# A change to a kernel

A Trainium2 kernel in raw Bass. Each change is traced through the code before it is run; then its result is given, and at the end why.

## The inputs

From the reference program:

~~~python
D_MODEL = 1024
BATCH = 1
SEQ = 512
DEPTH = 2
GRID_W = 64
CTX_LEN = 256
N_GROUPS = 4
HEADS = 4
HEAD_DIM = D_MODEL // (N_GROUPS * HEADS)
MIX_WIDTH = N_GROUPS * HEADS * HEAD_DIM
NA_WIN_R = 8
NA_WIN_C = 16
MLA_Q_LORA = 3 * D_MODEL // 16
MLA_KV_LORA = D_MODEL // 8
MLA_NOPE = HEAD_DIM
MLA_ROPE = HEAD_DIM // 2
MLA_V = HEAD_DIM
SWA_HKV = 2
SWA_GROUP = HEADS // SWA_HKV
SWA_WINDOW = 128
DIFF_DH = HEAD_DIM // 2
D_FF = 4 * D_MODEL
BLK = 128
ROPE_BASE = 10000.0
EPS = 1e-6
NEG_INF = -1e30
IN_SIZES = (
    HEADS * HEAD_DIM, HEADS * HEAD_DIM, HEADS * HEAD_DIM,
    MLA_Q_LORA, MLA_KV_LORA, MLA_ROPE,
    HEADS * HEAD_DIM, SWA_HKV * HEAD_DIM, SWA_HKV * HEAD_DIM,
    HEADS * 2 * DIFF_DH, HEADS * 2 * DIFF_DH, HEADS * HEAD_DIM,
)
IN_COLS = sum(IN_SIZES)
kernel_name = 'hybrid_parallel_heads_dit_block'
_drawn_inputs = setup_inputs
def setup_inputs(seed: int = 0) -> dict:
    key = jax.random.key(seed)
    ks = jax.random.split(key, 21)
    f32 = jnp.float32
    def nrm(k, shape, scale):
        return jax.random.normal(k, shape, f32) * scale
    def gain(k, shape):
        return 1.0 + 0.05 * jax.random.normal(k, shape, f32)
    return {
        'x': nrm(ks[0], (BATCH, SEQ, D_MODEL), 1.0),
        'c': nrm(ks[1], (BATCH, D_MODEL), 1.0),
        'ctx': nrm(ks[2], (BATCH, CTX_LEN, D_MODEL), 1.0),
        'c_ctx': nrm(ks[3], (D_MODEL,), 1.0),
        'w_ada': nrm(ks[4], (DEPTH, D_MODEL, 6 * D_MODEL), 0.5 * D_MODEL ** -0.5),
        'b_ada': nrm(ks[5], (DEPTH, 6 * D_MODEL), 0.02),
        'norm_attn_g': gain(ks[6], (DEPTH, D_MODEL)),
        'w_in': nrm(ks[7], (DEPTH, D_MODEL, IN_COLS), D_MODEL ** -0.5),
        'na_rpb': nrm(ks[8], (DEPTH, HEADS, 2 * NA_WIN_R - 1, 2 * NA_WIN_C - 1), 0.1),
        'mla_q_norm_g': gain(ks[9], (DEPTH, MLA_Q_LORA)),
        'mla_w_uq': nrm(ks[10], (DEPTH, MLA_Q_LORA, HEADS * (MLA_NOPE + MLA_ROPE)), MLA_Q_LORA ** -0.5),
        'mla_kv_norm_g': gain(ks[11], (DEPTH, MLA_KV_LORA)),
        'mla_w_ukv': nrm(ks[12], (DEPTH, MLA_KV_LORA, HEADS * (MLA_NOPE + MLA_V)), MLA_KV_LORA ** -0.5),
        'swa_sink': nrm(ks[13], (DEPTH, HEADS), 0.5),
        'diff_lambda': nrm(ks[14], (DEPTH, 4, DIFF_DH), 0.1),
        'diff_norm_g': gain(ks[15], (DEPTH, HEAD_DIM)),
        'w_out': nrm(ks[16], (DEPTH, MIX_WIDTH, D_MODEL), MIX_WIDTH ** -0.5),
        'norm_mlp_g': gain(ks[17], (DEPTH, D_MODEL)),
        'w_up': nrm(ks[18], (DEPTH, D_MODEL, D_FF), D_MODEL ** -0.5),
        'w_down': nrm(ks[19], (DEPTH, D_FF, D_MODEL), D_FF ** -0.5),
        'final_norm_g': gain(ks[20], (D_MODEL,)),
    }
def setup_inputs(seed=0):
    import zlib
    import numpy as np
    out = dict(_drawn_inputs(seed))
    spreads = {}
    factors = {'norm_attn_g': 7.021,
     'na_rpb': 8.0,
     'mla_q_norm_g': 8.0,
     'mla_w_uq': 2.81,
     'mla_kv_norm_g': 8.0,
     'swa_sink': 8.0,
     'diff_lambda': 3.496,
     'diff_norm_g': 7.517}
    for name, (base, spread) in spreads.items():
        noise = np.random.default_rng([zlib.crc32(name.encode()), seed]).standard_normal(out[name].shape)
        drawn = base * np.exp(spread * noise) if base else spread * noise
        out[name] = jnp.asarray(drawn.astype(out[name].dtype))
    for name, factor in factors.items():
        out[name] = (out[name] * factor).astype(out[name].dtype)
    return out
~~~

## The kernel

This version passes the check below. Parts that the changes do not touch are left out, as marked.

~~~python
from contextlib import ExitStack
import numpy as np
import concourse.bass as bass
from concourse import mybir
P = 128
D = 1024
KT = D // P
S, C = 512, 256
TOK = S + C
DEPTH = 2
HEADS, DH = 4, 64
GRID_W = 64
NA_COLS = 16
QLORA, KVLORA, ROPE = 192, 128, 32
NCHUNK = 32
NQ = 4
CPQ = NCHUNK // NQ
NADA = 6 * KT
EPS = 1e-6
NEG = -1e30
LOWEST = -3.0e38
ROPE_BASE = 10000.0
LAM_INIT = [0.8 - 0.6 * float(np.exp(-0.3 * l)) for l in range(DEPTH)]
GROUPS = "ACBD"
TILES = {
# ... lines 26 to 31 left out
NIN = 19
MIX0 = {"A": 0, "B": 2, "C": 4, "D": 6}
SCALE = {"A": DH ** -0.5, "B": (DH + ROPE) ** -0.5, "C": DH ** -0.5, "D": (DH // 2) ** -0.5}
V_BADA, V_GATTN, V_GMLP, V_GQ, V_GKV, V_DNG, V_SINK, V_LAM = 0, 48, 56, 64, 66, 67, 68, 72
V_LEN = 72 + 128
M_ID, M_ONES, M_BONES, M_P64, M_P32, M_REP, M_RROT = range(7)
RAW, WR, ZR, PR = 3, 3, 3, 4
LAG = 2
F32 = mybir.dt.float32
F32R = mybir.dt.float32r
ALU = mybir.AluOpType
ACT = mybir.ActivationFunctionType
AXX = mybir.AxisListType.X
def segs(width):
    return [(0, S)] + ([(S, C)] if width > S else [])
class Step:
    def __init__(self, kind=None, acc=None, b=None, br=None, c=None, col=None, comps=None, done=None, first=None,
                 g=None, gin=None, h=None, hb=None, hi=None, hs=None, i=None, j=None, job=None, jobs=None, kt=None,
                 l=None, last=None, lo=None, loc=None, m=None, mix=None, mul=None, n=None, pieces=None, qlo=None,
                 qp=None, qt=None, relu=None, slot=None, sq=None, std=None, su=None, sum=None, t=None, tiles=None,
                 tr=None, tu=None, u2=None, un=None, units=None, us=None, uses=None, what=None, which=None, width=None,
                 wl=None, wq=None, x=None, z=None, zd=None):
        self.kind = kind
        self.acc = acc
# ... lines 56 to 60 left out
        self.done = done
# ... lines 62 to 72 left out
        self.kt = kt
# ... lines 74 to 93 left out
        self.tr = tr
        self.tu = tu
# ... lines 96 to 101 left out
        self.which = which
# ... lines 103 to 108 left out
class Plan:
    def __init__(self):
        self.n = {}
        self.raw = []
        self.raw_free = []
        self.big_free = []
        self.t_free = []
        self.o_free = []
        self.z_free = [[] for _ in range(ZR)]
        self.nz = 0
        self.steps = []
        self.build()
    def tick(self, name):
        self.n[name] = self.n.get(name, 0) + 1
        return self.n[name]
    def add(self, kind, **kw):
        s = Step(kind=kind, **kw)
        self.steps.append(s)
        return s
    def big(self):
        self.big_free.append(None)
        return len(self.big_free) - 1, self.tick("big_ready")
    def tbank(self):
        self.t_free.append(None)
        return len(self.t_free) - 1, self.tick("t_ready")
    def wblock(self, name, l, idx):
        i = self.tick("split_done")
        self.raw.append((name, l, idx))
        self.raw_free.append(("split_done", i))
        return Step(n=len(self.raw) - 1, i=i)
    def hilo(self):
        return self.tick("hi_done"), self.tick("lo_done")
    def ada(self, l, count):
        for _ in range(count):
            j = self.ada_next[l]
            if j >= NADA:
                return
            self.ada_next[l] += 1
            tu, tr = self.tbank()
            self.raw.append(("ada", l, j))
            self.raw_free.append(("t_ready", tr))
            done = self.tick("ada_done")
            self.t_free[tu] = ("ada_done", done)
            self.ada_at[l, j] = done
            self.add("ada", l=l, j=j, n=len(self.raw) - 1, tu=tu, tr=tr, done=done)
    def ssq(self, m, width):
        a = self.tick("sq_done")
        d = self.tick("acc_done") if m else None
        self.add("ssq", m=m, width=width, sq=a, acc=d)
    def norm(self, l, which, width):
        su, br = self.big()
        std = self.tick("std_done")
        self.big_free[su] = ("std_done", std)
        sq, acc = self.n["sq_done"], self.n["acc_done"]
        hs = []
        for _ in range(KT):
            if which == "final":
                hs.append(self.tick("y_done"))
            else:
                t = self.tick("t_done")
                hs.append((t, *self.hilo()))
        self.h_at = hs
        self.z_free = [[] for _ in range(ZR)]
        self.add("norm", l=l, which=which, width=width, su=su, br=br, std=std, acc=acc, hs=hs)
    def zslot(self):
        z = self.nz % ZR
        self.nz += 1
        w, self.z_free[z] = self.z_free[z], []
        return z, w
    def inproj(self, l, g):
        self.nz = 0
        self.gin += {"A": 0, "C": 2, "B": 3, "D": 0}[g]
        post = []
        for j, (what, slot) in enumerate(TILES[g]):
            width = S if (l == DEPTH - 1 and what in ("q", "qr", "cq")) else TOK
            b = self.wblock("in", l, TILE0[g] + j)
            su, br = self.big()
            b.end = br
# ... lines 187 to 190 left out
            else:
                st.z, st.zwait = self.zslot()
                st.zd = self.tick("z_done")
                self.big_free[su] = ("z_done", st.zd)
            if l == 0:
                self.ada(0, 2)
            for p in post:
                self.post(*p)
            post = [(l, g, what, slot, width, st)] if what in ("v", "qr", "kr") else []
        for p in post:
            self.post(*p)
        if g == "B":
            self.bprep(l)
    def post(self, l, g, what, slot, width, src):
        if what == "v":
            pieces = []
            for kt, n in ((0, 4), (4, 2)):
                tu, tr = self.tbank()
                hi, lo = self.hilo()
                self.t_free[tu] = ("lo_done", lo)
                pieces.append(Step(kt=kt, n=n, tu=tu, tr=tr, hi=hi, lo=lo))
            self.z_free[src.z] = [("t_ready", pieces[-1].tr)]
            self.add("vpost", slot=slot, z=src.z, zd=src.zd, pieces=pieces)
        else:
            tu, tr = self.tbank()
            mul = self.tick("rope_done")
            rs = self.tick("rope_done")
            hi, lo = self.hilo()
            self.t_free[tu] = ("rope_done", mul)
            self.z_free[src.z] = [("lo_done", lo)]
            self.add("rope", g=g, gin=self.gin, slot=slot, z=src.z, zd=src.zd, width=width, tu=tu, tr=tr, mul=mul, sum=rs, hi=hi, lo=lo)
    def bprep(self, l):
        wq = S if l == DEPTH - 1 else TOK
        s = self.add("bprep", l=l, gin=self.gin, wq=wq, zd=self.n["z_done"])
        s.sq = [self.tick("sq_done") for _ in range(3)]
        s.ssq_q, s.ssq_kv = self.big(), self.big()
        s.std = [self.tick("std_done") for _ in range(2)]
        self.big_free[s.ssq_q[0]] = ("std_done", s.std[0])
        self.big_free[s.ssq_kv[0]] = ("std_done", s.std[1])
        s.cn = [self.tick("cn_done") for _ in range(2)]
        s.rep, s.krot = self.big(), self.tbank()
        s.krope = self.tick("rope_done")
        self.big_free[s.rep[0]] = ("rope_done", s.krope)
        self.t_free[s.krot[0]] = ("rope_done", s.krope)
        s.khl = self.hilo()
        s.q = []
        for _ in range(2):
            u = self.big()
            hl = self.hilo()
            self.big_free[u[0]] = ("lo_done", hl[1])
            s.q.append((u, hl))
        s.qr = self.big()
        s.qz = self.tick("z_done")
        self.big_free[s.qr[0]] = ("z_done", s.qz)
        s.k = []
        for _ in range(2):
            u = self.big()
            hl = self.hilo()
            self.big_free[u[0]] = ("lo_done", hl[1])
            s.k.append((u, hl))
        s.qrot = self.tbank()
        s.qmul = self.tick("rope_done")
        s.qrope = self.tick("rope_done")
        self.t_free[s.qrot[0]] = ("rope_done", s.qmul)
        s.qhl = self.hilo()
        s.v = []
        for _ in range(3):
            u = self.tbank()
            hl = self.hilo()
            self.t_free[u[0]] = ("lo_done", hl[1])
            s.v.append((u, hl))
    def attention(self, l, g):
# ... lines 263 to 283 left out
                        job.tiles.append((qt, loc)) if u.last else None
                jobs.append(job)
        st = self.add("attn", l=l, g=g, gin=self.gin, units=units, jobs=jobs, qlo=qlo, comps=comps)
        for i in range(len(units) + LAG + 1):
            if i < len(units):
                u = units[i]
                u.su, u.br = self.big()
# ... lines 291 to 316 left out
        st.end_o = self.n["o_ready"]
        st.end_sum = self.n["osum_done"]
# ... lines 319 to 327 left out
        st.mix = [self.tick("mix_done") for _ in range(2)]
        st.prev_out = self.last_out
        for z in range(ZR):
            self.z_free[z] = [("mix_done", st.mix[1])]
    def mlp(self, l):
        width = TOK if l < DEPTH - 1 else S
        for qd in range(NQ):
            us = []
            for c in range(CPQ):
                b = self.wblock("up", l, qd * CPQ + c)
                su, br = self.big()
                relu = self.tick("relu_done")
                self.big_free[su] = ("relu_done", relu)
                u2 = self.tick("u2_done")
                hi, lo = self.hilo()
                us.append(lo)
                b.end = br
                self.add("up", l=l, b=b, c=c, su=su, br=br, relu=relu, u2=u2, hi=hi, lo=lo, width=width, hs=self.h_at)
                if l + 1 < DEPTH:
                    self.ada(l + 1, 1)
            for m in range(KT):
                b = self.wblock("down", l, qd * KT + m)
                su, br = self.big()
                x = self.tick("x_done")
# ... lines 352 to 354 left out
                if qd == NQ - 1:
                    self.ssq(m, width)
                    self.steps[-1].after = x
                if l + 1 < DEPTH:
                    self.ada(l + 1, 1)
    def build(self):
        self.nu = 0
        self.gin = 0
        self.ada_next = [0] * DEPTH
        self.ada_at = {}
        self.last_out = None
        for m in range(KT):
            self.ssq(m, TOK)
            self.steps[-1].after = None
        self.ada(0, 2 * KT)
        for l in range(DEPTH):
            self.norm(l, "attn", TOK)
            for g in GROUPS:
                self.inproj(l, g)
                self.attention(l, g)
                self.outproj(l, g)
            self.norm(l, "mlp", TOK if l < DEPTH - 1 else S)
            self.mlp(l)
        self.norm(DEPTH - 1, "final", S)
        blocks = [s.b for s in self.steps if s.kind in ("in", "out", "up", "down")]
        users = [s for s in self.steps if s.kind in ("in", "out", "up", "down")]
        for i, s in enumerate(users):
            s.ahead = blocks[0:3] if i == 0 else blocks[i + 2:i + 3]
            for b in s.ahead:
                b.before = blocks[b.i - 1 - WR].end if b.i > WR else 0
    def outproj(self, l, g):
        st = self.steps[-1]
        width = TOK if l < DEPTH - 1 else S
        for hb in range(2):
            b = self.wblock("out", l, MIX0[g] + hb)
            uses = []
            for mm in range(4):
                su, br = self.big()
                x = self.tick("x_done")
                self.big_free[su] = ("x_done", x)
                uses.append(Step(m=4 * hb + mm, su=su, br=br, x=x))
            b.end = uses[-1].br
            st.out_n = b.n
            self.add("out", l=l, g=g, b=b, hb=hb, uses=uses, width=width, mix=st.mix[1])
            if g == GROUPS[-1]:
                for u in uses:
                    self.ssq(u.m, width)
                    self.steps[-1].after = u.x
            self.last_out = uses[-1].br
def build_program(nc, xt, cvec, vecs, gfin, mats, rope, maskna, masksw, rpb, wuq, wukv,
                  w_ada, w_in, w_out, w_up, w_down, out):
    plan = Plan()
    dram = {"ada": w_ada, "in": w_in, "out": w_out, "up": w_up, "down": w_down}
    steps = plan.steps
    with ExitStack() as ctx:
        def sb(name, shape, dt=F32):
            return ctx.enter_context(nc.sbuf_tensor(name, shape, dt))
# ... lines 412 to 415 left out
        raw = sb("raw", [P, RAW, D])
        w_hi, w_lo = sb("w_hi", [P, WR, D], F32R), sb("w_lo", [P, WR, D], F32R)
        z = sb("z", [P, ZR, TOK])
        gs = sb("gs", [P, 2048])
        pb = sb("pb", [P, PR, TOK])
# ... lines 421 to 425 left out
        vec = sb("vec", [P, DEPTH, V_LEN])
        gf = sb("gf", [P, KT])
        cv, cs = sb("cv", [P, KT, 2]), sb("cs", [P, KT, 2])
        ada = sb("ada", [P, DEPTH, NADA, 2])
# ... lines 430 to 437 left out
        big = [ctx.enter_context(nc.psum_tensor(f"big{i}", [P, 1024], F32)) for i in range(2)]
        tb = [ctx.enter_context(nc.psum_tensor(f"tb{i}", [P, 512], F32)) for i in range(2)]
        ob = [ctx.enter_context(nc.psum_tensor(f"ob{i}", [P, 512], F32)) for i in range(2)]
        def semaphore(name):
            return ctx.enter_context(nc.semaphore(name))
        acc_done = semaphore("acc_done")
        ada_done = semaphore("ada_done")
        bias_done = semaphore("bias_done")
        big_ready = semaphore("big_ready")
        cexp_done = semaphore("cexp_done")
        cn_done = semaphore("cn_done")
        const_in = semaphore("const_in")
        diff_done = semaphore("diff_done")
        dve_step = semaphore("dve_step")
        exp_done = semaphore("exp_done")
        group_in = semaphore("group_in")
        half_done = semaphore("half_done")
        hi_done = semaphore("hi_done")
        hi_split = semaphore("hi_split")
        lam_dot = semaphore("lam_dot")
        lam_exp = semaphore("lam_exp")
        ln_done = semaphore("ln_done")
        lo_done = semaphore("lo_done")
        mix_done = semaphore("mix_done")
        mix_half = semaphore("mix_half")
        nmax_done = semaphore("nmax_done")
        o_ready = semaphore("o_ready")
        osum_done = semaphore("osum_done")
        pnorm_done = semaphore("pnorm_done")
        r_done = semaphore("r_done")
        relu_done = semaphore("relu_done")
        rope_done = semaphore("rope_done")
        silu_done = semaphore("silu_done")
        split_done = semaphore("split_done")
        sq_done = semaphore("sq_done")
        std_done = semaphore("std_done")
        t_done = semaphore("t_done")
        t_ready = semaphore("t_ready")
        u2_done = semaphore("u2_done")
        x_done = semaphore("x_done")
        x_in = semaphore("x_in")
        y_done = semaphore("y_done")
        z_done = semaphore("z_done")
        zeros_done = semaphore("zeros_done")
        raw_in = [semaphore(f"raw_in{i}") for i in range(RAW)]
        bias_in = [semaphore(f"bias_in{i}") for i in range(2)]
        out_done = [semaphore(f"out_done{i}") for i in range(PR)]
        sems = {"split_done": split_done, "t_ready": t_ready, "lo_done": lo_done, "z_done": z_done, "exp_done": exp_done,
                "bias_done": bias_done, "x_done": x_done, "relu_done": relu_done, "std_done": std_done,
                "rope_done": rope_done, "ada_done": ada_done, "mix_done": mix_done}
        block = ctx.enter_context(nc.Block())
        def big_free(use):
            name, value = plan.big_free[use - 2]
            return sems[name], value
        def t_free(use):
            name, value = plan.t_free[use - 2]
            return sems[name], value
        def qk(slot, part):
            return arena[:, 2 * slot + part, :]
        vals = arena[:, 12:16, :].rearrange("p a b -> p (a b)").rearrange(
            "p (t h s d) -> p t h s d", t=6, h=HEADS, s=2)
        def as32(ap):
            return ap.bitcast(F32)
        attns = [s for s in steps if s.kind == "attn"]
        group_no = {}
# ... lines 503 to 505 left out
        def _(sp):
            sp.dma_start(x[:, :, :], xt).then_inc(x_in, 16)
            for dst, src in ((vec[:, :, :], vecs), (gf[:, :], gfin), (cv[:, :, :], cvec),
                             (mt[:, :, :], mats), (mna[:, :], maskna)):
                sp.dma_start(dst, src).then_inc(const_in, 16)
            at = 0
            def blocks_until(n):
                nonlocal at
                while at < n:
                    name, l, idx = plan.raw[at]
                    if at >= RAW:
                        freed_by, value = plan.raw_free[at - RAW]
                        sp.wait_ge(sems[freed_by], value)
                    sp.dma_start(raw[:, at % RAW, :], dram[name][l, idx]).then_inc(raw_in[at % RAW], 16)
                    at += 1
            for s in steps:
                if s.kind == "in":
                    blocks_until(s.b.n + 1)
                    if s.first:
                        k = group_no[s.l, s.g]
                        if k:
                            sp.wait_ge(mix_done, attns[k - 1].mix[1])
                        if s.g == "A":
                            for h in range(2):
                                sp.dma_start(gs[:, h * 1024:(h + 1) * 1024], rpb[s.l, h]).then_inc(bias_in[h], 16)
                        if s.g == "C":
                            sp.dma_start(rt[:, :, :], rope[0]).then_inc(group_in, 16)
                            sp.dma_start(gs[:, 0:3 * P], masksw).then_inc(group_in, 16)
                        if s.g == "B":
                            sp.dma_start(rt[:, :, :], rope[1]).then_inc(group_in, 16)
                            sp.dma_start(gs[:, 0:768], wuq[s.l]).then_inc(group_in, 16)
                            sp.dma_start(gs[:, 768:1280], wukv[s.l]).then_inc(group_in, 16)
                if s.kind == "attn":
                    blocks_until(s.out_n + 1)
                if s.kind == "attn" and s.g == "A":
                    for h in range(2, HEADS):
                        sp.wait_ge(bias_done, max(u.bias[1] for u in s.units if u.h == h - 2 and u.biased))
                        sp.dma_start(gs[:, (h - 2) * 1024:(h - 1) * 1024], rpb[s.l, h]).then_inc(bias_in[h - 2], 16)
                if s.kind in ("ada",):
                    blocks_until(s.n + 1)
                if s.kind in ("out", "up", "down"):
                    blocks_until(s.b.n + 1)
                if s.kind == "norm" and s.which == "final":
                    for k in range(KT):
                        sp.wait_ge(y_done, s.hs[k])
                        sp.dma_start(out[:, k, :], pb[:, k % PR, 0:S]).then_inc(out_done[k % PR], 16)
            for k in range(PR):
                sp.wait_ge(out_done[k], 16 * (KT // PR))
        @block.gpsimd
        def _(pool):
            def split_lo(b):
                pool.wait_ge(hi_split, b.i)
                sl = (b.i - 1) % WR
                pool.tensor_tensor(w_lo[:, sl, :], raw[:, b.n % RAW, :], as32(w_hi[:, sl, :]), ALU.subtract).then_inc(split_done, 1)
# ... lines 560 to 577 left out
        def _(act):
            def hi_copy(dst, src, value):
                act.activation(dst, src, ACT.Copy).then_inc(hi_done, 1)
            def rope_hi(s_hi, s_sum, src, slot, width):
                act.wait_ge(rope_done, s_sum)
                hi_copy(qk(slot, 0)[:, 0:width], src, s_hi)
            def rsqrt(dst, tmp, total, n, value):
                act.activation(tmp, total, ACT.Ln, bias=eps[:, :], scale=1.0 / n).then_inc(ln_done, 1)
                act.wait_ge(ln_done, value)
                act.activation(dst, tmp, ACT.Exp, scale=-0.5).then_inc(std_done, 1)
            def split_hi(b):
                act.wait_ge(raw_in[b.n % RAW], 16 * (b.n // RAW + 1))
                if b.before:
                    act.wait_ge(big_ready, b.before)
                act.activation(w_hi[:, (b.i - 1) % WR, :], raw[:, b.n % RAW, :], ACT.Copy).then_inc(hi_split, 1)
# ... lines 593 to 596 left out
            for s in steps:
# ... lines 598 to 628 left out
                elif s.kind == "vpost":
                    for p in s.pieces:
                        act.wait_ge(t_ready, p.tr)
                        src = tb[p.tu % 2][:, 0:p.n * P].rearrange("p (t h d) -> p t h d", t=p.n, h=2)
                        hi_copy(vals[:, p.kt:p.kt + p.n, 2 * s.slot:2 * s.slot + 2, 0, :], src, p.hi)
                elif s.kind == "rope":
                    rope_hi(s.hi, s.sum, z[:, s.z, 0:s.width], s.slot, s.width)
                elif s.kind == "bprep":
                    act.wait_ge(z_done, s.zd)
                    act.activation(pb[:, 0, 0:s.wq], z[:, 0, 0:s.wq], ACT.Square).then_inc(sq_done, 1)
                    act.activation(pb[0:DH, 1, 0:s.wq], z[0:DH, 1, 0:s.wq], ACT.Square).then_inc(sq_done, 1)
                    act.activation(pb[:, 2, :], z[:, 2, :], ACT.Square).then_inc(sq_done, 1)
# ... lines 641 to 655 left out
                    for t, (u, hl) in enumerate(s.v):
                        act.wait_ge(t_ready, u[1])
                        hi_copy(vals[:, 2 * t:2 * t + 2, :, 0, :],
                                tb[u[0] % 2][:, :].rearrange("p (t h d) -> p t h d", t=2, h=HEADS), hl[0])
                elif s.kind == "attn":
                    sc = SCALE[s.g]
                    if s.g == "D":
                        act.wait_ge(lam_dot, 2 * s.l + 2)
                        act.activation(lam[:, 2:4], lam[:, 0:2], ACT.Exp).then_inc(lam_exp, 1)
                    for i in range(len(s.units) + LAG + 1):
# ... lines 666 to 713 left out
        def _(dve):
            steps_done = [0]
            def link(ins):
                steps_done[0] += 1
                ins.then_inc(dve_step, 1)
                dve.wait_ge(dve_step, steps_done[0])
            def lo_sub(dst, src, hi, value, hi_value):
                dve.wait_ge(hi_done, hi_value)
                dve.tensor_tensor(dst, src, as32(hi), ALU.subtract).then_inc(lo_done, 1)
            def low(s, k):
                shift = 0 if s.which == "attn" else 3 * KT
                dve.wait_ge(hi_done, s.hs[k][1])
                for v, (c0, n) in enumerate(segs(s.width)):
                    ins = dve.scalar_tensor_tensor(out=h_lo[:, k, c0:c0 + n], in0=pb[:, k % PR, c0:c0 + n],
                                                   scalar=ada[:, s.l, shift + k, v:v + 1],
                                                   in1=as32(h_hi[:, k, c0:c0 + n]), op0=ALU.add, op1=ALU.subtract)
                ins.then_inc(lo_done, 1)
            link(dve.memset(eps[:, :], EPS))
            dve.memset(zeros[:, :], 0.0).then_inc(zeros_done, 1)
# ... lines 733 to 736 left out
            link(dve.tensor_scalar(amul[:, :, :], amul[:, :, :], 1.0, None, ALU.add))
            link(dve.reciprocal(amul[:, :, :], amul[:, :, :]))
            dve.tensor_tensor(cs[:, :, :], cv[:, :, :], amul[:, :, :], ALU.mult).then_inc(silu_done, 1)
            n_bias = [0, 0]
            for s in steps:
                if s.kind == "ssq":
                    dve.wait_ge(sq_done, s.sq)
                    if s.m:
                        if s.m > 1:
                            dve.wait_ge(acc_done, s.acc - 1)
                        dve.tensor_tensor(z[:, 2, 0:s.width], z[:, 2, 0:s.width], z[:, s.m % 2, 0:s.width], ALU.add).then_inc(acc_done, 1)
                elif s.kind == "ada":
                    dve.wait_ge(t_ready, s.tr)
                    dve.tensor_scalar(ada[:, s.l, s.j, :], tb[s.tu % 2][:, 0:2], vec[:, s.l, V_BADA + s.j:V_BADA + s.j + 1],
                                           None, ALU.add).then_inc(ada_done, 1)
                elif s.kind == "norm":
                    dve.wait_ge(std_done, s.std)
                    if s.which != "final":
                        base = 0 if s.which == "attn" else 3 * KT
                        gcol = V_GATTN if s.which == "attn" else V_GMLP
                        dve.wait_ge(ada_done, plan.ada_at[s.l, base + 2 * KT - 1])
                        link(dve.scalar_tensor_tensor(out=amul[:, :, :], in0=ada[:, s.l, base + KT:base + 2 * KT, :], scalar=1.0,
                                                      in1=vec[:, s.l, gcol:gcol + KT].unsqueeze(2).broadcast_to([P, KT, 2]),
# ... lines 760 to 842 left out
                elif s.kind == "attn":
# ... lines 844 to 929 left out
                    if s.g == "D":
                        width = TOK if s.l < DEPTH - 1 else S
                        dve.wait_ge(osum_done, s.end_sum)
                        for t, d in enumerate(s.dn):
                            dve.wait_ge(std_done, d.std)
                            dve.scalar_tensor_tensor(out=z[:, t, 0:width], in0=z[:, t, 0:width], scalar=dgain[:, 0:1],
                                                          in1=pb[:, t, 0:width], op0=ALU.mult, op1=ALU.mult).then_inc(cn_done, 1)
                elif s.kind in ("out", "down"):
                    uses = s.uses if s.kind == "out" else [s]
                    gate = 2 * KT if s.kind == "out" else 5 * KT
                    if s.kind == "out":
                        dve.wait_ge(ada_done, plan.ada_at[s.l, gate + KT - 1])
                    for u in uses:
                        dve.wait_ge(big_ready, u.br)
                        if u.x > KT:
# ... lines 945 to 959 left out
        def _(pe):
            def mm(dst, lhs, rhs, start, stop):
                return pe.matmul(dst, lhs, rhs, start=start, stop=stop)
            def dense(dst, wsl, act_hi, act_lo, ks, wcols, width, need=None):
                n = len(ks)
                for i, k in enumerate(ks):
                    if need is not None:
                        pe.wait_ge(lo_done, need[i])
                    wc = wcols(k)
                    for p, (w, a) in enumerate(((w_hi, act_hi), (w_hi, act_lo), (w_lo, act_hi))):
                        for c0, m in segs(width):
                            ins = mm(dst[:, c0:c0 + m], w[:, wsl, wc:wc + P], a(k)[:, c0:c0 + m],
                                     i == 0 and p == 0, i == n - 1 and p == 2)
                return ins
            def plain(dst, terms, width):
                for c0, m in segs(width):
                    for i, (w, a) in enumerate(terms):
                        ins = mm(dst[:, c0:c0 + m], w, a[:, c0:c0 + m], i == 0, i == len(terms) - 1)
                return ins
            def mat(i):
                return mt[:, i, :]
# ... lines 981 to 1021 left out
            def operands(g, h, t):
                if g == "A":
                    return [(h // 2, 2 + h // 2, slice(DH * (h % 2), DH * (h % 2) + DH))]
                if g == "C":
                    return [(h % 2, 2, slice(DH * (h // 2), DH * (h // 2) + DH))]
                if g == "B":
                    return [(h // 2, 3 + h // 2, slice(DH * (h % 2), DH * (h % 2) + DH)),
                            (2, 5, slice(ROPE * h, ROPE * h + ROPE))]
                c = 2 * h + t
                return [(c // 4, 2 + c // 4, slice(32 * (c % 4), 32 * (c % 4) + 32))]
            def attn(s):
                pe.wait_ge(lo_done, s.qlo)
                for i in range(len(s.units) + LAG + 1):
# ... lines 1035 to 1062 left out
                    if 0 <= j < len(s.units) and s.units[j].last:
# ... lines 1064 to 1068 left out
                        for p in u.pieces:
                            if p.tu >= 2:
                                pe.wait_ge(*t_free(p.tu))
                            for n in range(p.n):
                                c = p.col + n * P
                                ins = pe.transpose(tb[p.tu % 2][:, n * P:(n + 1) * P], pb[:, u.un % PR, c:c + P], mat(M_ID))
                            ins.then_inc(t_ready, 1)
                if s.g == "D":
                    for t, d in enumerate(s.dn):
                        width = TOK if s.l < DEPTH - 1 else S
                        pe.wait_ge(sq_done, d.sq)
                        if d.su >= 2:
                            pe.wait_ge(*big_free(d.su))
                        plain(big[d.su % 2], [(mat(M_BONES), pb[:, t, :])], width).then_inc(big_ready, 1)
            pe.wait_ge(const_in, 16 * 5)
            pe.wait_ge(silu_done, 1)
            for s in steps:
                if s.kind == "ada":
                    pe.wait_ge(raw_in[s.n % RAW], 16 * (s.n // RAW + 1))
                    if s.tu >= 2:
                        pe.wait_ge(*t_free(s.tu))
                    for k in range(KT):
                        ins = mm(tb[s.tu % 2][:, 0:2], raw[:, s.n % RAW, k * P:(k + 1) * P], cs[:, k, :], k == 0, k == KT - 1)
                    ins.then_inc(t_ready, 1)
                elif s.kind == "norm":
                    pe.wait_ge(acc_done, s.acc)
                    if s.su >= 2:
                        pe.wait_ge(*big_free(s.su))
                    plain(big[s.su % 2], [(mat(M_ONES), z[:, 2, :])], s.width).then_inc(big_ready, 1)
                elif s.kind == "in":
                    pe.wait_ge(split_done, s.b.i)
                    if s.su >= 2:
                        pe.wait_ge(*big_free(s.su))
# ... lines 1102 to 1145 left out
def _matrices():
# ... lines 1147 to 1150 left out
    def rot(n):
        r = np.zeros((n, n), np.float32)
        for d in range(n // 2):
            r[d + n // 2, d] = -1.0
            r[d, d + n // 2] = 1.0
        return r
    m[:, M_P64] = np.kron(np.eye(2), rot(64))
    m[:, M_P32] = np.kron(np.eye(4), rot(32))
    m[DH:DH + ROPE, M_REP] = np.tile(np.eye(ROPE), (1, HEADS))
    m[DH:DH + ROPE, M_RROT] = np.tile(rot(ROPE), (1, HEADS))
    return m
def _rope_table(dim):
    nf = dim // 4
    freqs = (np.float32(ROPE_BASE) ** (-np.arange(nf, dtype=np.float32) / np.float32(nf))).astype(np.float32)
    t = np.arange(S)
    row, column = (t // GRID_W).astype(np.float32), (t % GRID_W).astype(np.float32)
    ang = np.concatenate([row[:, None] * freqs, column[:, None] * freqs], axis=1).astype(np.float32)
    f = np.arange(P) % (dim // 2)
    return np.stack([np.cos(ang)[:, f].T, np.sin(ang)[:, f].T], axis=1).astype(np.float32)
def _column_mask():
    qc = np.arange(P) % GRID_W
    c0 = np.clip(qc - NA_COLS // 2, 0, GRID_W - NA_COLS)[:, None]
    kc = np.arange(GRID_W)[None, :]
    return np.where((kc >= c0) & (kc < c0 + NA_COLS), 0.0, NEG).astype(np.float32)
def _window_mask():
    q, k = np.arange(P)[:, None], np.arange(P)[None, :]
    return np.concatenate([np.where(k >= q, 0.0, NEG), np.zeros((P, P)), np.where(k <= q, 0.0, NEG)], axis=1).astype(np.float32)
def _cols(v):
    return v.reshape(-1, P).T
# ... lines 1180 to 1192 left out
def _w_in_blocks(w):
    a, b, c, d = 0, 768, 1120, 1632
    order = list(range(a, a + 768))
    order += list(range(b, b + QLORA)) + list(range(b + 320, b + 352)) + [-1] * 32 + list(range(b + QLORA, b + 320))
    for h in (0, 2, 1, 3):
        order += list(range(c + DH * h, c + DH * (h + 1)))
    order += list(range(c + 256, c + 512)) + list(range(d, d + 768))
    padded = np.concatenate([w, np.zeros_like(w[:, :, :1])], axis=2)
    return np.ascontiguousarray(
        padded[:, :, order].reshape(DEPTH, KT, P, NIN, P).transpose(0, 3, 2, 1, 4)).reshape(DEPTH, NIN, P, D)
def _blocks(w, n):
    return np.ascontiguousarray(w.reshape(DEPTH, KT, P, n, P).transpose(0, 3, 2, 1, 4)).reshape(DEPTH, n, P, D)
def _rpb_windows(rpb):
    qc, kc = np.arange(GRID_W)[:, None], np.arange(GRID_W)[None, :]
    dc = np.clip(kc - qc + NA_COLS - 1, 0, 2 * NA_COLS - 2)
    win = rpb[:, :, :, dc].transpose(0, 1, 3, 2, 4)
    pad = np.zeros_like(win[:, :, :, :1])
    both = np.stack([np.concatenate([win, pad], axis=3), np.concatenate([pad, win], axis=3)], axis=2)
    return np.ascontiguousarray(both).reshape(DEPTH, HEADS, P, 1024)
def kernel(x, c, ctx, c_ctx, w_ada, b_ada, norm_attn_g, w_in, na_rpb, mla_q_norm_g, mla_w_uq, mla_kv_norm_g, mla_w_ukv,
# ... lines 1213 to 1227 left out
    arrays = {
# ... lines 1229 to 1237 left out
        "rpb": _rpb_windows(a["na_rpb"]),
        "wuq": uq.reshape(DEPTH, 2, P, 384).transpose(0, 2, 1, 3).reshape(DEPTH, P, 768),
        "wukv": a["mla_w_ukv"][:, :, kcols + vcols],
        "w_ada": _blocks(a["w_ada"], NADA),
        "w_in": _w_in_blocks(a["w_in"]),
        "w_out": wo.transpose(0, 1, 4, 3, 2, 5, 6).reshape(DEPTH, 8, P, D),
        "w_up": _blocks(a["w_up"], NCHUNK),
# ... lines 1245 to 1248 left out
    args = {k: nc.dram_tensor(k + "_dram", v.shape, F32, kind="ExternalInput").ap() for k, v in arrays.items()}
    out = nc.dram_tensor("out_dram", (P, KT, S), F32, kind="ExternalOutput").ap()
# ... lines 1251 to 1255 left out
~~~

## The check

Each version is built for the chip and then run in the instruction-level simulator with its race detector on. The run must end, and the outputs must be finite and agree with the reference within bounds. A version can fail by a data race, a semaphore race, a deadlock, NaN or inf, wrong values, a read of memory that it has not written, or a refusal by the build. The simulator fills memory that was never written with NaN and refuses most reads of bytes that still belong to an earlier tile. The race detector takes semaphore waits and drains, with what follows from them, as order. Queue order serves between TensorE's matmuls and transposes, except in the row-tile case below; on another engine it does not order a compute instruction's write after an earlier compute instruction's read, whatever the distance. It also counts as data races, when nothing orders them, two engines on one PSUM bank and 32-partition quadrant, reads included; two matmuls from different row tiles of one tiling mode into one bank and quadrant; and two Pool instructions in which different Q7 cores both read or both write the same 16 partitions, the cores being counted from each operand's start partition. A wait on an engine's compute instruction covers its earlier compute instructions. Most reads of SBUF or PSUM bytes last written under another tensor's name are refused, padding included.

## Change 1, to the kernel above

~~~diff
--- before.py
+++ after.py
@@ -16,6 +16,9 @@
 NQ = 4
 CPQ = NCHUNK // NQ
 NADA = 6 * KT
+ACOLS = 512
+AHC = 6 * D // ACOLS
+AKB = D // (2 * P)
 EPS = 1e-6
 NEG = -1e30
 LOWEST = -3.0e38
@@ -132,25 +135,38 @@
         self.t_free.append(None)
         return len(self.t_free) - 1, self.tick("t_ready")
     def wblock(self, name, l, idx):
-        i = self.tick("split_done")
-        self.raw.append((name, l, idx))
-        self.raw_free.append(("split_done", i))
-        return Step(n=len(self.raw) - 1, i=i)
+        b = Step(i=self.tick("split_done"))
+        b.source = (name, l, idx)
+        return b
     def hilo(self):
         return self.tick("hi_done"), self.tick("lo_done")
-    def ada(self, l, count):
+    def ada(self, l, count, where, double=False):
         for _ in range(count):
-            j = self.ada_next[l]
-            if j >= NADA:
+            i = self.ada_next[l]
+            if i >= AHC * AKB:
                 return
             self.ada_next[l] += 1
-            tu, tr = self.tbank()
-            self.raw.append(("ada", l, j))
-            self.raw_free.append(("t_ready", tr))
-            done = self.tick("ada_done")
-            self.t_free[tu] = ("ada_done", done)
-            self.ada_at[l, j] = done
-            self.add("ada", l=l, j=j, n=len(self.raw) - 1, tu=tu, tr=tr, done=done)
+            if not double:
+                self.ada_sum()
+            s = self.add("ada", l=l, i=i, j=i // AKB, kt=2 * (i % AKB))
+            s.where, s.par = where, (s.j % 2 if double else 1)
+            s.part = self.tick("ada_part")
+            s.lo_before = self.n.get("lo_done", 0)
+            if double:
+                self.ada_sum()
+            if i % AKB == AKB - 1:
+                self.ada_pending = s
+    def ada_sum(self):
+        s, self.ada_pending = self.ada_pending, None
+        if s is None:
+            return
+        tu, tr = self.tbank()
+        done = self.tick("ada_done")
+        self.t_free[tu] = ("ada_done", done)
+        for t in range(ACOLS // P):
+            self.ada_at[s.l, s.j * (ACOLS // P) + t] = done
+        a = self.add("adasum", l=s.l, j=s.j, tu=tu, tr=tr, done=done)
+        a.where, a.par, a.part = s.where, s.par, s.part
     def ssq(self, m, width):
         a = self.tick("sq_done")
         d = self.tick("acc_done") if m else None
@@ -180,6 +196,8 @@
         self.gin += {"A": 0, "C": 2, "B": 3, "D": 0}[g]
         post = []
         for j, (what, slot) in enumerate(TILES[g]):
+            if l == 0:
+                self.ada(0, {"A": (2, 2, 1, 1, 1, 1), "C": (1, 1, 1, 1), "B": (2, 1, 1), "D": (2, 2, 1, 1, 1, 1)}[g][j], "pb")
             width = S if (l == DEPTH - 1 and what in ("q", "qr", "cq")) else TOK
             b = self.wblock("in", l, TILE0[g] + j)
             su, br = self.big()
@@ -192,11 +210,10 @@
                 st.z, st.zwait = self.zslot()
                 st.zd = self.tick("z_done")
                 self.big_free[su] = ("z_done", st.zd)
-            if l == 0:
-                self.ada(0, 2)
             for p in post:
                 self.post(*p)
             post = [(l, g, what, slot, width, st)] if what in ("v", "qr", "kr") else []
+        self.ada_sum()
         for p in post:
             self.post(*p)
         if g == "B":
@@ -222,6 +239,7 @@
     def bprep(self, l):
         wq = S if l == DEPTH - 1 else TOK
         s = self.add("bprep", l=l, gin=self.gin, wq=wq, zd=self.n["z_done"])
+        s.ada_before = self.n["ada_done"]
         s.sq = [self.tick("sq_done") for _ in range(3)]
         s.ssq_q, s.ssq_kv = self.big(), self.big()
         s.std = [self.tick("std_done") for _ in range(2)]
@@ -284,6 +302,7 @@
                         job.tiles.append((qt, loc)) if u.last else None
                 jobs.append(job)
         st = self.add("attn", l=l, g=g, gin=self.gin, units=units, jobs=jobs, qlo=qlo, comps=comps)
+        st.ada_before = self.n["ada_done"]
         for i in range(len(units) + LAG + 1):
             if i < len(units):
                 u = units[i]
@@ -334,6 +353,8 @@
         for qd in range(NQ):
             us = []
             for c in range(CPQ):
+                if l + 1 < DEPTH:
+                    self.ada(*((l, 1, "gs") if qd == 0 else (l + 1, 1, "gs")))
                 b = self.wblock("up", l, qd * CPQ + c)
                 su, br = self.big()
                 relu = self.tick("relu_done")
@@ -343,9 +364,11 @@
                 us.append(lo)
                 b.end = br
                 self.add("up", l=l, b=b, c=c, su=su, br=br, relu=relu, u2=u2, hi=hi, lo=lo, width=width, hs=self.h_at)
+            if qd == 0:
+                self.ada_sum()
+            for m in range(KT):
                 if l + 1 < DEPTH:
-                    self.ada(l + 1, 1)
-            for m in range(KT):
+                    self.ada(l + 1, 1, "gs")
                 b = self.wblock("down", l, qd * KT + m)
                 su, br = self.big()
                 x = self.tick("x_done")
@@ -355,18 +378,19 @@
                 if qd == NQ - 1:
                     self.ssq(m, width)
                     self.steps[-1].after = x
-                if l + 1 < DEPTH:
-                    self.ada(l + 1, 1)
+        self.ada_sum()
     def build(self):
         self.nu = 0
         self.gin = 0
         self.ada_next = [0] * DEPTH
         self.ada_at = {}
+        self.ada_pending = None
         self.last_out = None
         for m in range(KT):
             self.ssq(m, TOK)
             self.steps[-1].after = None
-        self.ada(0, 2 * KT)
+        self.ada(0, 4 * AKB, "pb", double=True)
+        self.ada_sum()
         for l in range(DEPTH):
             self.norm(l, "attn", TOK)
             for g in GROUPS:
@@ -382,6 +406,16 @@
             s.ahead = blocks[0:3] if i == 0 else blocks[i + 2:i + 3]
             for b in s.ahead:
                 b.before = blocks[b.i - 1 - WR].end if b.i > WR else 0
+        for s in self.steps:
+            if s.kind == "ada":
+                s.n = len(self.raw)
+                self.raw.append(("ada", s.l, s.i))
+                self.raw_free.append(("ada_part", s.part))
+            for b in s.ahead if s.kind in ("in", "out", "up", "down") else []:
+                b.n = len(self.raw)
+                self.raw.append(b.source)
+                self.raw_free.append(("split_done", b.i))
+            s.loads = len(self.raw)
     def outproj(self, l, g):
         st = self.steps[-1]
         width = TOK if l < DEPTH - 1 else S
@@ -394,7 +428,6 @@
                 self.big_free[su] = ("x_done", x)
                 uses.append(Step(m=4 * hb + mm, su=su, br=br, x=x))
             b.end = uses[-1].br
-            st.out_n = b.n
             self.add("out", l=l, g=g, b=b, hb=hb, uses=uses, width=width, mix=st.mix[1])
             if g == GROUPS[-1]:
                 for u in uses:
@@ -442,6 +475,7 @@
             return ctx.enter_context(nc.semaphore(name))
         acc_done = semaphore("acc_done")
         ada_done = semaphore("ada_done")
+        ada_part = semaphore("ada_part")
         bias_done = semaphore("bias_done")
         big_ready = semaphore("big_ready")
         cexp_done = semaphore("cexp_done")
@@ -484,7 +518,8 @@
         out_done = [semaphore(f"out_done{i}") for i in range(PR)]
         sems = {"split_done": split_done, "t_ready": t_ready, "lo_done": lo_done, "z_done": z_done, "exp_done": exp_done,
                 "bias_done": bias_done, "x_done": x_done, "relu_done": relu_done, "std_done": std_done,
-                "rope_done": rope_done, "ada_done": ada_done, "mix_done": mix_done}
+                "rope_done": rope_done, "ada_done": ada_done, "ada_part": ada_part,
+                "mix_done": mix_done}
         block = ctx.enter_context(nc.Block())
         def big_free(use):
             name, value = plan.big_free[use - 2]
@@ -496,6 +531,9 @@
             return arena[:, 2 * slot + part, :]
         vals = arena[:, 12:16, :].rearrange("p a b -> p (a b)").rearrange(
             "p (t h s d) -> p t h s d", t=6, h=HEADS, s=2)
+        def ada_acc(s, v):
+            k = 2 * s.par + v
+            return pb[:, k, 0:ACOLS] if s.where == "pb" else gs[:, k * ACOLS:(k + 1) * ACOLS]
         def as32(ap):
             return ap.bitcast(F32)
         attns = [s for s in steps if s.kind == "attn"]
@@ -519,13 +557,15 @@
                     sp.dma_start(raw[:, at % RAW, :], dram[name][l, idx]).then_inc(raw_in[at % RAW], 16)
                     at += 1
             for s in steps:
+                blocks_until(s.loads)
                 if s.kind == "in":
-                    blocks_until(s.b.n + 1)
                     if s.first:
                         k = group_no[s.l, s.g]
                         if k:
                             sp.wait_ge(mix_done, attns[k - 1].mix[1])
                         if s.g == "A":
+                            if s.l:
+                                sp.wait_ge(ada_done, plan.ada_at[s.l, NADA - 1])
                             for h in range(2):
                                 sp.dma_start(gs[:, h * 1024:(h + 1) * 1024], rpb[s.l, h]).then_inc(bias_in[h], 16)
                         if s.g == "C":
@@ -535,16 +575,10 @@
                             sp.dma_start(rt[:, :, :], rope[1]).then_inc(group_in, 16)
                             sp.dma_start(gs[:, 0:768], wuq[s.l]).then_inc(group_in, 16)
                             sp.dma_start(gs[:, 768:1280], wukv[s.l]).then_inc(group_in, 16)
-                if s.kind == "attn":
-                    blocks_until(s.out_n + 1)
                 if s.kind == "attn" and s.g == "A":
                     for h in range(2, HEADS):
                         sp.wait_ge(bias_done, max(u.bias[1] for u in s.units if u.h == h - 2 and u.biased))
                         sp.dma_start(gs[:, (h - 2) * 1024:(h - 1) * 1024], rpb[s.l, h]).then_inc(bias_in[h - 2], 16)
-                if s.kind in ("ada",):
-                    blocks_until(s.n + 1)
-                if s.kind in ("out", "up", "down"):
-                    blocks_until(s.b.n + 1)
                 if s.kind == "norm" and s.which == "final":
                     for k in range(KT):
                         sp.wait_ge(y_done, s.hs[k])
@@ -634,6 +668,7 @@
                 elif s.kind == "rope":
                     rope_hi(s.hi, s.sum, z[:, s.z, 0:s.width], s.slot, s.width)
                 elif s.kind == "bprep":
+                    act.wait_ge(ada_done, s.ada_before)
                     act.wait_ge(z_done, s.zd)
                     act.activation(pb[:, 0, 0:s.wq], z[:, 0, 0:s.wq], ACT.Square).then_inc(sq_done, 1)
                     act.activation(pb[0:DH, 1, 0:s.wq], z[0:DH, 1, 0:s.wq], ACT.Square).then_inc(sq_done, 1)
@@ -659,6 +694,7 @@
                                 tb[u[0] % 2][:, :].rearrange("p (t h d) -> p t h d", t=2, h=HEADS), hl[0])
                 elif s.kind == "attn":
                     sc = SCALE[s.g]
+                    act.wait_ge(ada_done, s.ada_before)
                     if s.g == "D":
                         act.wait_ge(lam_dot, 2 * s.l + 2)
                         act.activation(lam[:, 2:4], lam[:, 0:2], ACT.Exp).then_inc(lam_exp, 1)
@@ -737,6 +773,7 @@
             link(dve.tensor_scalar(amul[:, :, :], amul[:, :, :], 1.0, None, ALU.add))
             link(dve.reciprocal(amul[:, :, :], amul[:, :, :]))
             dve.tensor_tensor(cs[:, :, :], cv[:, :, :], amul[:, :, :], ALU.mult).then_inc(silu_done, 1)
+            dve.wait_ge(silu_done, 1)
             n_bias = [0, 0]
             for s in steps:
                 if s.kind == "ssq":
@@ -746,9 +783,27 @@
                             dve.wait_ge(acc_done, s.acc - 1)
                         dve.tensor_tensor(z[:, 2, 0:s.width], z[:, 2, 0:s.width], z[:, s.m % 2, 0:s.width], ALU.add).then_inc(acc_done, 1)
                 elif s.kind == "ada":
+                    dve.wait_ge(raw_in[s.n % RAW], 16 * (s.n // RAW + 1))
+                    if s.kt:
+                        dve.wait_ge(ada_part, s.part - 1)
+                    elif s.lo_before:
+                        dve.wait_ge(lo_done, s.lo_before)
+                    for k in range(2):
+                        for v in range(2):
+                            acc, w, scalar = ada_acc(s, v), raw[:, s.n % RAW, k * ACOLS:(k + 1) * ACOLS], cs[:, s.kt + k, v:v + 1]
+                            if s.kt + k == 0:
+                                ins = dve.tensor_scalar(acc, w, scalar, None, ALU.mult)
+                            else:
+                                ins = dve.scalar_tensor_tensor(out=acc, in0=w, scalar=scalar, in1=acc, op0=ALU.mult, op1=ALU.add)
+                        if k == 0:
+                            link(ins)
+                    ins.then_inc(ada_part, 1)
+                elif s.kind == "adasum":
+                    j0, n = s.j * (ACOLS // P), ACOLS // P
                     dve.wait_ge(t_ready, s.tr)
-                    dve.tensor_scalar(ada[:, s.l, s.j, :], tb[s.tu % 2][:, 0:2], vec[:, s.l, V_BADA + s.j:V_BADA + s.j + 1],
-                                           None, ALU.add).then_inc(ada_done, 1)
+                    dve.tensor_tensor(ada[:, s.l, j0:j0 + n, :], tb[s.tu % 2][:, 0:2 * n].rearrange("p (m v) -> p m v", v=2),
+                                      vec[:, s.l, V_BADA + j0:V_BADA + j0 + n].unsqueeze(2).broadcast_to([P, n, 2]),
+                                      ALU.add).then_inc(ada_done, 1)
                 elif s.kind == "norm":
                     dve.wait_ge(std_done, s.std)
                     if s.which != "final":
@@ -937,8 +992,7 @@
                 elif s.kind in ("out", "down"):
                     uses = s.uses if s.kind == "out" else [s]
                     gate = 2 * KT if s.kind == "out" else 5 * KT
-                    if s.kind == "out":
-                        dve.wait_ge(ada_done, plan.ada_at[s.l, gate + KT - 1])
+                    dve.wait_ge(ada_done, plan.ada_at[s.l, gate + KT - 1])
                     for u in uses:
                         dve.wait_ge(big_ready, u.br)
                         if u.x > KT:
@@ -1081,14 +1135,15 @@
                             pe.wait_ge(*big_free(d.su))
                         plain(big[d.su % 2], [(mat(M_BONES), pb[:, t, :])], width).then_inc(big_ready, 1)
             pe.wait_ge(const_in, 16 * 5)
-            pe.wait_ge(silu_done, 1)
             for s in steps:
-                if s.kind == "ada":
-                    pe.wait_ge(raw_in[s.n % RAW], 16 * (s.n // RAW + 1))
+                if s.kind == "adasum":
+                    pe.wait_ge(ada_part, s.part)
                     if s.tu >= 2:
                         pe.wait_ge(*t_free(s.tu))
-                    for k in range(KT):
-                        ins = mm(tb[s.tu % 2][:, 0:2], raw[:, s.n % RAW, k * P:(k + 1) * P], cs[:, k, :], k == 0, k == KT - 1)
+                    for m in range(ACOLS // P):
+                        for v in range(2):
+                            ins = mm(tb[s.tu % 2][:, 2 * m + v:2 * m + v + 1], ada_acc(s, v)[:, m * P:(m + 1) * P],
+                                     mat(M_ONES)[:, 0:1], True, True)
                     ins.then_inc(t_ready, 1)
                 elif s.kind == "norm":
                     pe.wait_ge(acc_done, s.acc)
@@ -1238,7 +1293,7 @@
         "rpb": _rpb_windows(a["na_rpb"]),
         "wuq": uq.reshape(DEPTH, 2, P, 384).transpose(0, 2, 1, 3).reshape(DEPTH, P, 768),
         "wukv": a["mla_w_ukv"][:, :, kcols + vcols],
-        "w_ada": _blocks(a["w_ada"], NADA),
+        "w_ada": a["w_ada"].reshape(DEPTH, AKB, 2, P, AHC, ACOLS).transpose(0, 4, 1, 3, 2, 5).reshape(DEPTH, AHC * AKB, P, D),
         "w_in": _w_in_blocks(a["w_in"]),
         "w_out": wo.transpose(0, 1, 4, 3, 2, 5, 6).reshape(DEPTH, 8, P, D),
         "w_up": _blocks(a["w_up"], NCHUNK),
~~~

### Trace

**Step 1. The hunks.**
- Constants: `ACOLS`=512, `AHC`=12, `AKB`=4.
- `wblock` stops appending to `raw`. `ada` issues quarter-K blocks and `ada_sum` emits `adasum`. New semaphore `ada_part`.
- `inproj`, `bprep`, `attention`, `mlp`, `build`: new positions and counts, and `ada_before`. Raw order is now built at the end, with `s.loads`.
- `ada_acc`: accumulators in `pb` slots or `gs` columns of 512.
- SP: `blocks_until(s.loads)` at each step; a wait on `ada_done` before layer 1's rpb load.
- ACT: waits on `ada_done` in bprep and attn.
- DVE: `silu_done` wait, multiply-adds from `raw`, `adasum` reading `tb`, gate wait for down.
- PE: column sums by ones; `silu_done` wait removed.
- Host: new `w_ada` layout.

**Step 2. Layout and arithmetic.** The reshape is (2,4,2,128,12,512), and the transpose gives (2,12,4,128,2,512), then (2,48,128,1024). Block i = 4j+kb, as `j=i // AKB, kt=2 * (i % AKB)` reads it. Column half k holds rows (2kb+k)·128+p, matched by `cs[:, s.kt + k, v:v+1]`. After kb=3, acc[p,col] has all 8 k-tiles. PE's `acc.T @ ones` sums partitions; column m·128+p lands on partition p at 2m+v. DVE reads 0:8 as (m,v) and adds `V_BADA + j0 + m`. Is `M_ONES` one or 1/D? `_matrices` is partly left out; the norm passes its total through `rsqrt` with `scale=1.0 / n`, which fits plain ones.

**Step 3. Operands.** `scalar_tensor_tensor` has SBUF fp32 inputs starting at partition 0 and in place output. `adasum` has one PSUM input. Each matmul has K=128, M=128, N=1 in one bank. Eight matmuls all use `True, True`: the Trainium skill's PSUM page says start clears bits, not data, so earlier columns keep their values, and none accumulates. Legal, and columns 0:8 are all written before the read.

**Step 4. Coverage.** Layer 0 starts with 16 blocks, j=0..3, columns 0..15; the attention norm waits on column 15. A adds 2+2+1+1+1+1=8 (j=4,5), C 4 (j=6), B 4 (j=7), D 8 (j=8,9), total 40. Out waits on column 23, j=5, summed by the `ada_sum()` closing A. The MLP norm waits on 39, j=9, closed in D. The first 8 up steps add j=10,11; `if qd == 0: self.ada_sum()` precedes down, which waits on 47. Layer 1 gets 8+16·3=56 opportunities for 48; the last pending sum falls to the closing `self.ada_sum()`. Every `ada_at` key exists.

**Step 5. Initial double buffering.** i=0..3 use `pb` 0,1; i=4 starts `pb` 2,3, then adasum(0) follows. i=8 returns to `pb` 0,1. Can PE still be reading? DVE already ran adasum(0), with `dve.wait_ge(t_ready, s.tr)`, so PE has finished. Likewise i=12 follows adasum(1). With single buffering, `if not double: self.ada_sum()` puts the sum before the next write. Closed.

**Step 6. DVE read after write.** In one block, k=0 writes v=0 and v=1, then `link(ins)` waits. k=1 reads afterwards. `ins.then_inc(ada_part, 1)` covers all four. The next block waits `s.part - 1`, which is precisely its predecessor. At kt=0 the first trip is `tensor_scalar`, so no unwritten acc is read. `cs` is covered by `dve.wait_ge(silu_done, 1)`. `vec` is read after `t_ready`, and PE waited `const_in` 80 first; PE no longer reads `cs`, so the removed wait is not owed.

**Step 7. Raw ring and progress.** Raw order is now step order: an ada block at its step, weight blocks at `ahead`. First trip: n=0..2 free; n=3 waits `ada_part`=1. At the first in step, n=16,17 are ada, n=18,19,20 blocks 0,1,2. Block 1 waits n=16's `ada_part`, block 2 n=17's; both need only the norm's lo. Middle trip: block i+2's slot is freed by something loaded three earlier, consumed at or before the same step; block i+1's split waits for block i-2's `end`, an earlier PE step. At a group's first in, SP loads before waiting on `mix_done`, which asks nothing later of SP. In A's attention step, the loads already issued suffice. The ACT and Pool split loops are left out; `ahead` is their only printed feed. `raw_in` counts use n//RAW+1, and overwrites wait `ada_part` or `split_done`, after all readers. No cycle appears.

**Step 8. `pb` hand-offs.** i=16 writes `pb` 2,3 after the norm: `lo_before` counts the norm's lo ticks, and each lo follows `hi_done`, so ACT's and DVE's reads are over. Group C's first ada waits for A's attention lo ticks, which follow the PE transposes of `pb`. In the other direction, ACT squares into `pb` in bprep and exponentials in attention: `act.wait_ge(ada_done, s.ada_before)` waits for the sum, hence PE's read. DVE writers stand after adasum in DVE's stream. One doubt: rope steps in C run while j=6 is accumulating; if their temporary were `pb` 2 or 3 the sum would break. Those DVE lines are left out; the single accumulator's `par` 1 leaves slots 0,1 free, but nothing printed settles it.

**Step 9. `gs` hand-offs.** `par` 1 means columns 1024:2048. B's wukv ends at 1280; its reads precede lo ticks in bprep, and j=10 at kt=0 waits `lo_before`. A's rpb reads are older. Layer 1's rpb DMA waits `ada_done` of column 47 in layer 1, after every PE read. Whether relu or u2 scratch touches the upper half of `gs` is in left-out lines.

**Step 10. `tb` and wait values.** `adasum` takes its `tbank` when added, so `t_ready` ticks follow PE order; deferred posts tick afterwards. PE waits `t_free`, and the bank is released by `ada_done`. `lo_before` is taken before the pending post's ticks, so DVE never waits for its own later lo, provided DVE runs steps in order as its loop prints.

**Step 11. Weighing.** No printed line shows a fault. The riskiest new access is the DVE write into `pb`/`gs` over earlier readers, closed by the `lo_before` wait and adasum's `t_ready` wait; the reverse is closed for ACT's writes into `pb` by its `ada_before` wait, and for layer 1's rpb DMA into `gs` by SP's wait on `ada_done`. The remaining risk is hidden rope or MLP scratch. The forecast is a pass.

Verdict before the run: it passes the check (chance of passing: 77 in 100).

### Result

The version passed the check.

## Why change 1 passed

A near version failed with a data race:

~~~text
RaceCondition: Single-core race (core 0)
WRITE(pb) without proper synchronization with prior op READ(pb) which is DVE instruction #111, but this WRITE is only synchronized with DVE instructions through #110.
Prior Instruction I-4205 : DVE TensorScalarPtr wait:S[hi_done]>=7 out=[dt.float32r@h_lo_set+4608:[[6144, 128], [1, 512]]] in=[dt.float32@pb_set+1536:[[3072, 128], [1, 512]], dt.float32@ada_set+12:[[192, 128], [1, 1]], dt.float32@h_hi_set+4608:[[6144, 128], [1, 512]]] op0=AluOpType.add reverse0=False op1=AluOpType.subtract reverse1=False apply_transpose=False is_tensor_scalar_addr=False is_scalar_tensor_tensor=True is_tensor_tensor_scan=False negate_second_output=False 
[cut]
~~~

From that version to this one:

~~~diff
--- before.py
+++ after.py
@@ -152,4 +152,5 @@
             s.where, s.par = where, (s.j % 2 if double else 1)
             s.part = self.tick("ada_part")
+            s.lo_before = self.n.get("lo_done", 0)
             if double:
                 self.ada_sum()
@@ -786,4 +787,6 @@
                     if s.kt:
                         dve.wait_ge(ada_part, s.part - 1)
+                    elif s.lo_before:
+                        dve.wait_ge(lo_done, s.lo_before)
                     for k in range(2):
                         for v in range(2):
~~~

The risky spot is the first multiply of block i=16 (a `tensor_scalar`, since its `kt` is 0), after the layer-0 attention norm. Its `par` is 1, so `ada_acc` puts v=0 in `pb` slot 2 and v=1 in slot 3, columns 0:512. The norm's `low` reads the same slots through `pb[:, k % PR, c0:c0 + n]`.

The near version's message shows that read: `pb_set+1536` is slot 2 (2·768), `h_lo_set+4608` is k=6 (6·768), and the wait is `hi_done` >= 7. The writer is cut off, but the hunks add a wait only before the writes of an `ada` block, and i=16's v=0 `tensor_scalar` is the first of those to reach slot 2 after this read. Both sit on DVE, and the check's stated rule is that queue order there does not order a write after an earlier read. The message says the same: synchronized only through #110, while the read is #111.

The two hunks close this. `s.lo_before = self.n.get("lo_done", 0)` records 8 for i=16, the norm's eight lo ticks. `dve.wait_ge(lo_done, s.lo_before)` then waits for them. Only the last piece of each `low` increments `lo_done`, but a wait on an instruction covers its earlier ones, so the first piece at k=6 is covered. Blocks with `s.kt` nonzero follow through `ada_part`. In the reverse direction, ACT's `act.wait_ge(ada_done, s.ada_before)` holds its `pb` writes until the sum has been read.

The trace in hindsight. The forecast was right. Step 8 decided it: it took i=16 to `pb` slots 2 and 3 and closed the norm's reads with `lo_before`, the lines the near version lacks. The counts recompute: 16+8+4+4+8=40 blocks before the MLP, 8 more to reach 48, and 8+16·3=56 layer-1 openings. Steps 2, 7, 8 and 9 left doubts on unprinted lines: the value of `M_ONES`, the split loops, rope scratch in `pb`, and MLP scratch in `gs`. The pass settles those for the simulator check only; nothing was run on a chip.

To carry over. When an accumulator moves into a buffer that earlier DVE instructions read, check for a semaphore wait covering those reads before its first overwrite, even when reader and writer share the DVE queue.
